# Interleaving the second-half output projection with the conv layernorm statistics, with explicit tensor-engine ordering and an earlier gate-modulation pass

A Trainium2 kernel in Tile, reviewed for correctness before it was run.

## The reference

~~~python
import math
import jax, jax.numpy as jnp
from jax import lax
import numpy as np
D_MODEL = 1024
BATCH = 1
SEQ = 1024
DEPTH = 2
MIX_WIDTH = D_MODEL
CONV_CH = MIX_WIDTH // 2
CONV_WIDTH = 31
SG_CH = MIX_WIDTH - CONV_CH
SG_HEADS = 4
SG_HEAD_DIM = SG_CH // SG_HEADS
SG_CHUNK = 128
IN_AB = 2 * CONV_CH + 2 * SG_CH
DIFF_HEAD_DIM = 64
DIFF_HEADS = D_MODEL // (2 * DIFF_HEAD_DIM)
Q_BLOCK = 128
N_BUCKETS = 32
MAX_DISTANCE = 128
D_FF = 4 * D_MODEL
N_EVEN = (DEPTH + 1) // 2
N_ODD = DEPTH // 2
RMS_EPS = 1e-6
LN_EPS = 1e-5
SUBLN_EPS = 1e-5
kernel_name = "hybrid_conv_gmlp_diffattn_adaln_encoder"
def rmsnorm(x, g, eps=RMS_EPS):
    xf = x.astype(jnp.float32)
    y = xf * lax.rsqrt(jnp.mean(xf * xf, axis=-1, keepdims=True) + eps)
    return (y * g.astype(jnp.float32)).astype(x.dtype)
def layernorm(x, g, b, eps=LN_EPS):
    xf = x.astype(jnp.float32)
    mu = jnp.mean(xf, axis=-1, keepdims=True)
    xc = xf - mu
    var = jnp.mean(xc * xc, axis=-1, keepdims=True)
    return (xc * lax.rsqrt(var + eps) * g.astype(jnp.float32) + b.astype(jnp.float32)).astype(x.dtype)
def modulate(h, shift, scale):
    return h * (1.0 + scale[:, None, :]) + shift[:, None, :]
def t5_bucket(rel):
    nb = N_BUCKETS // 2
    max_exact = nb // 2
    ret = jnp.where(rel > 0, nb, 0).astype(jnp.int32)
    n = jnp.abs(rel)
    nf = jnp.maximum(n, 1).astype(jnp.float32)
    large = max_exact + (jnp.log(nf / max_exact) / math.log(MAX_DISTANCE / max_exact)
                         * (nb - max_exact)).astype(jnp.int32)
    large = jnp.minimum(large, nb - 1)
    return ret + jnp.where(n < max_exact, n, large)
def conv_gmlp_mixer(h, w_in, conv_w, conv_b, conv_ln_g, conv_ln_b,
                    sg_ln_g, sg_ln_b, sg_w, sg_b, w_out):
    B, S, _ = h.shape
    z = h @ w_in
    a_val = z[..., :CONV_CH]
    a_gate = z[..., CONV_CH:2 * CONV_CH]
    z_sg = z[..., 2 * CONV_CH:]
    a = a_val * jax.nn.sigmoid(a_gate)
    pad = CONV_WIDTH // 2
    a = lax.conv_general_dilated(
        a, conv_w[:, None, :].astype(a.dtype), window_strides=(1,),
        padding=[(pad, pad)], dimension_numbers=('NWC', 'WIO', 'NWC'),
        feature_group_count=CONV_CH) + conv_b
    a = jax.nn.silu(layernorm(a, conv_ln_g, conv_ln_b))
    zs = jax.nn.gelu(z_sg, approximate=False)
    u = zs[..., :SG_CH]
    v = layernorm(zs[..., SG_CH:], sg_ln_g, sg_ln_b)
    v = v.reshape(B, S // SG_CHUNK, SG_CHUNK, SG_HEADS, SG_HEAD_DIM)
    v = jnp.einsum('gpq,bnqgc->bnpgc', sg_w, v) + sg_b.T[None, None, :, :, None]
    sg = u * v.reshape(B, S, SG_CH)
    return jnp.concatenate([a, sg], axis=-1) @ w_out
def diff_attention(h, w_qkv, lq1, lk1, lq2, lk2, subln_g, w_out, rel_bias, lambda_init):
    B, S, D = h.shape
    H, d = DIFF_HEADS, DIFF_HEAD_DIM
    q, k, v = jnp.split(h @ w_qkv, 3, axis=-1)
    q = q.reshape(B, S, H, 2, d) * (d ** -0.5)
    k = k.reshape(B, S, H, 2, d)
    v = v.reshape(B, S, H, 2 * d)
    f32 = jnp.float32
    lam = (jnp.exp(jnp.sum(lq1.astype(f32) * lk1.astype(f32)))
           - jnp.exp(jnp.sum(lq2.astype(f32) * lk2.astype(f32))) + lambda_init)
    nblk = S // Q_BLOCK
    q_blocks = jnp.moveaxis(q.reshape(B, nblk, Q_BLOCK, H, 2, d), 1, 0)
    key_pos = jnp.arange(S, dtype=jnp.int32)
    def block(args):
        qb, blk = args
        q_pos = blk * Q_BLOCK + jnp.arange(Q_BLOCK, dtype=jnp.int32)
        rel_idx = key_pos[None, :] - q_pos[:, None] + (S - 1)
        bias = jnp.transpose(jnp.take(rel_bias, rel_idx, axis=0), (2, 0, 1))
        logits = (jnp.einsum('bqhjd,bkhjd->bhjqk', qb, k).astype(f32)
                  + bias.astype(f32)[None, :, None])
        p = jax.nn.softmax(logits, axis=-1)
        attn = p[:, :, 0] - lam * p[:, :, 1]
        return jnp.einsum('bhqk,bkhe->bqhe', attn.astype(v.dtype), v)
    o = lax.map(block, (q_blocks, jnp.arange(nblk, dtype=jnp.int32)))
    o = jnp.moveaxis(o, 0, 1).reshape(B, S, H, 2 * d)
    o = rmsnorm(o, subln_g, SUBLN_EPS) * (1.0 - lambda_init)
    return o.reshape(B, S, D) @ w_out
def setup_inputs(seed: int = 0) -> dict:
    key = jax.random.key(seed)
    ks = iter(jax.random.split(key, 40))
    nrm = lambda shape, s: jax.random.normal(next(ks), shape, jnp.float32) * s
    gain = lambda shape: 1.0 + nrm(shape, 0.02)
    D = D_MODEL
    return {
        "x": nrm((BATCH, SEQ, D), 1.0),
        "c": nrm((BATCH, D), 1.0),
        "mix_norm_g": gain((DEPTH, D)),
        "mix_mod_w": nrm((DEPTH, D, 3 * D), 0.5 * D ** -0.5),
        "mix_mod_b": nrm((DEPTH, 3 * D), 0.02),
        "ab_w_in": nrm((N_EVEN, D, IN_AB), D ** -0.5),
        "conv_w": nrm((N_EVEN, CONV_WIDTH, CONV_CH), CONV_WIDTH ** -0.5),
        "conv_b": nrm((N_EVEN, CONV_CH), 0.02),
        "conv_ln_g": gain((N_EVEN, CONV_CH)),
        "conv_ln_b": nrm((N_EVEN, CONV_CH), 0.02),
        "sg_ln_g": gain((N_EVEN, SG_CH)),
        "sg_ln_b": nrm((N_EVEN, SG_CH), 0.02),
        "sg_w": nrm((N_EVEN, SG_HEADS, SG_CHUNK, SG_CHUNK), SG_CHUNK ** -0.5),
        "sg_b": nrm((N_EVEN, SG_HEADS, SG_CHUNK), 0.02),
        "ab_w_out": nrm((N_EVEN, MIX_WIDTH, D), MIX_WIDTH ** -0.5),
        "attn_w_qkv": nrm((N_ODD, D, 3 * D), D ** -0.5),
        "lam_q1": nrm((N_ODD, DIFF_HEAD_DIM), 0.1),
        "lam_k1": nrm((N_ODD, DIFF_HEAD_DIM), 0.1),
        "lam_q2": nrm((N_ODD, DIFF_HEAD_DIM), 0.1),
        "lam_k2": nrm((N_ODD, DIFF_HEAD_DIM), 0.1),
        "subln_g": gain((N_ODD, 2 * DIFF_HEAD_DIM)),
        "attn_w_out": nrm((N_ODD, D, D), D ** -0.5),
        "rel_bias_table": nrm((N_BUCKETS, DIFF_HEADS), 0.2),
        "mlp_norm_g": gain((DEPTH, D)),
        "mlp_mod_w": nrm((DEPTH, D, 3 * D), 0.5 * D ** -0.5),
        "mlp_mod_b": nrm((DEPTH, 3 * D), 0.02),
        "mlp_w1": nrm((DEPTH, D, D_FF), D ** -0.5),
        "mlp_w2": nrm((DEPTH, D_FF, D), D_FF ** -0.5),
        "final_norm_g": gain((D,)),
    }
def reference(x, c, mix_norm_g, mix_mod_w, mix_mod_b, ab_w_in, conv_w, conv_b,
              conv_ln_g, conv_ln_b, sg_ln_g, sg_ln_b, sg_w, sg_b, ab_w_out,
              attn_w_qkv, lam_q1, lam_k1, lam_q2, lam_k2, subln_g, attn_w_out,
              rel_bias_table, mlp_norm_g, mlp_mod_w, mlp_mod_b, mlp_w1, mlp_w2,
              final_norm_g):
    S = x.shape[1]
    c_act = jax.nn.silu(c)
    rel = jnp.arange(-(S - 1), S, dtype=jnp.int32)
    rel_bias = rel_bias_table[t5_bucket(rel)]
    for i in range(DEPTH):
        j = i // 2
        shift, scale, gate = jnp.split(c_act @ mix_mod_w[i] + mix_mod_b[i], 3, axis=-1)
        hdn = modulate(rmsnorm(x, mix_norm_g[i]), shift, scale)
        if i % 2 == 0:
            y = conv_gmlp_mixer(hdn, ab_w_in[j], conv_w[j], conv_b[j], conv_ln_g[j],
                                conv_ln_b[j], sg_ln_g[j], sg_ln_b[j], sg_w[j], sg_b[j],
                                ab_w_out[j])
        else:
            lambda_init = 0.8 - 0.6 * math.exp(-0.3 * i)
            y = diff_attention(hdn, attn_w_qkv[j], lam_q1[j], lam_k1[j], lam_q2[j],
                               lam_k2[j], subln_g[j], attn_w_out[j], rel_bias, lambda_init)
        x = x + gate[:, None, :] * y
        shift, scale, gate = jnp.split(c_act @ mlp_mod_w[i] + mlp_mod_b[i], 3, axis=-1)
        hdn = modulate(rmsnorm(x, mlp_norm_g[i]), shift, scale)
        x = x + gate[:, None, :] * (jnp.square(jax.nn.relu(hdn @ mlp_w1[i])) @ mlp_w2[i])
    return rmsnorm(x, final_norm_g)
_drawn_inputs = setup_inputs
def setup_inputs(seed=0):
    import zlib
    import numpy as np
    out = dict(_drawn_inputs(seed))
    spreads = {}
    factors = {'mix_norm_g': 8.0,
     'conv_b': 64.0,
     'conv_ln_g': 64.0,
     'conv_ln_b': 64.0,
     'sg_ln_g': 8.0,
     'sg_ln_b': 8.0,
     'sg_b': 8.0,
     'lam_q1': 3.654,
     'lam_q2': 5.672,
     'lam_k2': 4.53,
     'subln_g': 64.0,
     'rel_bias_table': 28.517,
     'mlp_norm_g': 4.735,
     'final_norm_g': 7.55}
    for name, (base, spread) in spreads.items():
        noise = np.random.default_rng([zlib.crc32(name.encode()), seed]).standard_normal(out[name].shape)
        drawn = base * np.exp(spread * noise) if base else spread * noise
        out[name] = __import__('jax').numpy.asarray(drawn.astype(out[name].dtype))
    for name, factor in factors.items():
        out[name] = (out[name] * factor).astype(out[name].dtype)
    return out
~~~

## The kernel before

This version passed the check below.

Parts that the change does not touch are left out, as marked.

~~~python
import math
from contextlib import ExitStack
import numpy as np
import concourse.bass as bass
import concourse.tile as tile
from concourse import mybir
from concourse._compat import with_exitstack
F32 = mybir.dt.float32
F32R = mybir.dt.float32r
AF = mybir.ActivationFunctionType
ALU = mybir.AluOpType
SB = bass.MemoryType.SB
PSUM = bass.MemoryType.PSUM
DRAM = bass.MemoryType.DRAM
P = 128
D = 1024
T = 1024
KT = D // P
C = 512
NC = T // C
H = 8
FF = 4096
NPH = 4
LAM_INIT = 0.8 - 0.6 * math.exp(-0.3)
RMS_EPS = 1e-6
LN_EPS = 1e-5
SUB_EPS = 1e-5
TAPS = 31
PAD = TAPS // 2
DVE_TAPS = 18
B_BUFS = 8
V_MIXG, V_MLPG, V_FING = 0, 16, 32
V_MODB = 40
V_CW = V_MODB + 96
V_CB = V_CW + 124
V_CLG, V_CLB = V_CB + 4, V_CB + 8
V_SLG, V_SLB = V_CB + 12, V_CB + 16
V_SUB = V_CB + 20
NV = V_SUB + 1
@with_exitstack
def trunk(ctx: ExitStack, tc: tile.TileContext, t_in, out):
    nc = tc.nc
    dve, act, pool, pe, sp = nc.vector, nc.scalar, nc.gpsimd, nc.tensor, nc.sync
    def f32(ap):
        return ap.bitcast(F32)
    def opened(**kw):
        return tc.tile_pool(reuse_waits="tile", **kw)
    const = ctx.enter_context(tc.tile_pool(name="const", bufs=1))
    dram = ctx.enter_context(tc.tile_pool(name="dram", bufs=1, space=DRAM))
    wp = ctx.enter_context(tc.tile_pool(name="wp", bufs=3))
    hp = ctx.enter_context(tc.tile_pool(name="hp", bufs=1))
    tmp = ctx.enter_context(tc.tile_pool(name="tmp", bufs=1))
    small = ctx.enter_context(tc.tile_pool(name="small", bufs=6))
    NOSYNC = mybir.DependencyInfo(mybir.DependencyClass.NoSync, mybir.DependencyReason.DATA)
    vec = const.tile([P, NV], F32, name="vec")
    mod = const.tile([P, 96], F32, name="mod")
    gA = const.tile([P, 32], F32, name="gA")
    ident = const.tile([P, P], F32, name="ident")
    ones_r = const.tile([P, P], F32R, name="ones_r")
    const.tile([P, 8], F32, name="fill")
    small.tile([P, 16], F32, name="fills", tag="fills", bufs=1)
    ctx.enter_context(tc.tile_pool(name="fillr", bufs=1, side="right")).tile([P, 24], F32, name="fillr")
    one = tmp.tile([P, P], F32, name="one", tag="sq", bufs=2)
    pool.memset(one, 1.0)
    dve.tensor_copy(out=ones_r, in_=one)
    ones = f32(ones_r)
    eps = const.tile([P, 2], F32, name="eps")
    eps_r, eps_l = eps[:, 0:1], eps[:, 1:2]
    pool.memset(eps_r, RMS_EPS)
    pool.memset(eps_l, LN_EPS)
    def load(dst, src):
        sp.dma_start(out=dst, in_=src)
    psb = []
    def bank():
        return psb[-1].tile([P, C], F32, name="ps", tag="mm")
    later = []
    def soon(fn, tiles=2):
        later.append([tiles, fn])
    def tick(n=1):
        for e in later:
            e[0] -= n
        while later and later[0][0] < 0:
            later.pop(0)[1]()
    def prep(src, own=None, eng=None):
        raw = wp.tile([P, D], F32, name="raw", tag="raw", bufs=3)
        load(raw, src)
        hi = (own or wp).tile([P, D], F32R, name="whi", tag="whi", bufs=1 if own else 3)
        lo = (own or wp).tile([P, D], F32R, name="wlo", tag="wlo", bufs=1 if own else 3)
        act.copy(out=hi, in_=raw)
        act.activation(out=lo, in_=f32(hi), func=AF.Copy, scale=-1.0)
        pool.dma_start(out=lo, in_=src, accum_op=ALU.add)
        return hi, lo
    class Stream:
        def __init__(self, srcs, ahead=2, eng=None):
            self.srcs, self.ahead, self.got, self.n, self.eng = srcs, ahead, {}, 0, eng
        def get(self, i):
            while self.n < min(len(self.srcs), i + 1 + self.ahead):
                self.got[self.n] = prep(self.srcs[self.n], eng=self.eng)
                self.n += 1
            return self.got[i]
    newest = [None]
    def mm3(ps, wh, wl, ah, al, first, last, resumed=False):
        pe.matmul(ps, wh, ah, start=first, stop=False, skip_group_check=resumed)
        pe.matmul(ps, wh, al, start=False, stop=False, skip_group_check=resumed)
        newest[0] = pe.matmul(ps, wl, ah, start=False, stop=last, skip_group_check=resumed)
    def kcol(k):
        return slice(k * P, (k + 1) * P)
    condp = ExitStack()
    cond = condp.enter_context(tc.tile_pool(name="cond", bufs=1, side="right"))
    cact = cond.tile([P, D], F32, name="cact")
    def mod_unit(d, n, after=None, raw=None):
        if raw is None:
            raw = cond.tile([P, D], F32, name="mraw", tag="mraw", bufs=2)
        load(raw, t_in["modw"][d, n])
        acc = mod[:, d * 24 + n:d * 24 + n + 1]
        i = dve.tensor_tensor_reduce(out=raw, in0=raw, in1=cact, op0=ALU.mult, op1=ALU.add,
                                     scale=1.0, scalar=0.0, accum_out=acc)
        if after is not None:
            tc.add_manual_dep(i.ins, after.ins.name, NOSYNC, reason="in the background")
    G_COL = [V_MIXG, V_MLPG, V_MIXG + 8, V_MLPG + 8]
    def mod_fin(d, n0, n1):
        cols = slice(d * 24 + n0, d * 24 + n1)
        vb = slice(V_MODB + d * 24 + n0, V_MODB + d * 24 + n1)
        dve.tensor_tensor(out=mod[:, cols], in0=mod[:, cols], in1=vec[:, vb], op=ALU.add)
        if 8 <= n0 < 16:
# ... lines 126 to 136 left out
    background = []
    def bg(n=1):
        for _ in range(n):
            if background:
                background.pop(0)()
    def queue_mod(d, groups, after=None):
        for n0 in groups:
            for n in range(n0, n0 + 8):
                background.append(lambda d=d, n=n: mod_unit(d, n, after or newest[0]))
            background.append(lambda d=d, n0=n0: mod_fin(d, n0, n0 + 8))
    def pin(after):
        t = act.preload_act_table_set("natural_log_exp_and_others")
        tc.add_manual_dep(t.ins, after.ins.name, NOSYNC, reason="table load")
        return t
    def rstd_of(ps, n, eps_t, width=C, after=None):
        v = tmp.tile([P, C], F32, name="v", tag="ht", bufs=3)[:, :width]
        dve.tensor_scalar(out=v, in0=ps, scalar1=1.0 / n, scalar2=eps_t, op0=ALU.mult, op1=ALU.add)
        return newton(v, ps, 1.0 / n, eps_t, width, after)
    def newton(v, src, scale, bias, width=C, after=None):
        ln = tmp.tile([P, C], F32, name="ln", tag="ln")[:, :width]
        with ExitStack() as st:
            if after is not None:
                st.enter_context(tc.issue_after(pin(after).ins))
            act.activation(out=ln, in_=src, func=AF.Ln, scale=scale, bias=bias)
        r = tmp.tile([P, C], F32, name="r", tag="r", bufs=2)[:, :width]
        act.activation(out=r, in_=ln, func=AF.Exp, scale=-0.5)
        t = ln
        dve.tensor_tensor(out=t, in0=r, in1=r, op=ALU.mult)
# ... lines 165 to 167 left out
    class Norm:
        def __init__(self):
            self.s, self.n, self.rstd = {}, {}, {}
        def add(self, c, xt, width=C):
            n = self.n[c] = self.n.get(c, 0) + 1
            sq = tmp.tile([P, C], F32, name="sq", tag="sq", bufs=2)[:, :width]
            act.activation(out=sq, in_=xt, func=AF.Square)
            if n == 1:
                self.s[c] = sq
            elif n == 2:
                ss = tmp.tile([P, C], F32, name="ss", tag="ss", bufs=2)[:, :width]
                dve.tensor_tensor(out=ss, in0=self.s[c], in1=sq, op=ALU.add)
                self.s[c] = ss
            else:
                dve.tensor_tensor(out=self.s[c], in0=self.s[c], in1=sq, op=ALU.add)
        def fin(self, c, width=C, pinned=False):
            ps = bank()[:, :width]
            last = pe.matmul(ps, ones, self.s[c], start=True, stop=True)
            self.rstd[c] = rstd_of(ps, D, eps_r, width, last if pinned else None)
        def h(self, c, m, xt, d):
            t = tmp.tile([P, C], F32, name="ht", tag="ht", bufs=3)
            dve.scalar_tensor_tensor(out=t, in0=xt, scalar=gcol(d, m), in1=self.rstd[c], op0=ALU.mult, op1=ALU.mult)
            if d % 2:
                hf = hp.tile([P, C], F32, name="hf", tag="h", bufs=32)
                act.activation(out=hf, in_=t, func=AF.Identity, bias=shift(d, m))
                return hf
            hh = hp.tile([P, C], F32R, name="hh", tag="h", bufs=32)
            hl = hp.tile([P, C], F32R, name="hl", tag="h", bufs=32)
            act.activation(out=hh, in_=t, func=AF.Identity, bias=shift(d, m))
            dve.scalar_tensor_tensor(out=hl, in0=t, scalar=shift(d, m), in1=f32(hh), op0=ALU.add, op1=ALU.subtract)
            return hh, hl
# ... lines 199 to 201 left out
    def open_x():
        st = ExitStack()
        xp = st.enter_context(opened(name="xp", bufs=1, side="right"))
        return st, [[xp.tile([P, C], F32, name=f"x{m}_{c}") for c in range(NC)] for m in range(KT)]
    xst, x = open_x()
    def load_x(c):
        for m in range(KT):
            load(x[m][c], t_in["xT"][m][:, c * C:(c + 1) * C])
    load(cact, bass.AP(t_in["c"].tensor, t_in["c"].offset, [[0, P], [1, D]]))
    csig = wp.tile([P, D], F32, name="raw", tag="raw", bufs=3)
    act.activation(out=csig, in_=cact, func=AF.Sigmoid)
    dve.tensor_tensor(out=cact, in0=cact, in1=csig, op=ALU.mult)
    load_x(0)
    load(vec, t_in["vec"])
    def upd(ps, d, m, c, xin=None):
        xo = x[m][c]
        dve.scalar_tensor_tensor(out=xo, in0=ps, scalar=gate(d, m), in1=xo if xin is None else xin,
                                 op0=ALU.mult, op1=ALU.add)
    def gemm(ps, w, acts, ks, c, first=True, last=True):
        wh, wl = w
        for k in ks:
            mm3(ps, wh[:, kcol(k)], wl[:, kcol(k)], acts[k][c][0], acts[k][c][1],
                first and k == ks[0], last and k == ks[-1])
    ks8 = list(range(KT))
    def project(get_w, acts, order, d, dn, pinned=False, part=None):
        nrm = Norm()
        hn = [[None] * NC for _ in range(KT)]
        if part is None:
            first, groups = 3, ([3, 4], [5, 6, 7])
            w = [get_w(m) for m in range(first)]
            for c in range(NC):
                po = [bank() for _ in range(first)]
                for k in order:
                    for m in range(first):
                        gemm(po[m], w[m], acts, [k], c, k == order[0], k == order[-1])
                for m in range(first):
                    upd(po[m], d, m, c)
        else:
            mid, (wh, wl) = part
            first, groups = len(mid), ([4], [5, 6, 7])
            k = order[-1]
            def finish(c):
                for m in range(first):
                    ps = bank()
                    mm3(ps, wh[:, kcol(m)], wl[:, kcol(m)], acts[k][c][0], acts[k][c][1], True, True)
                    upd(ps, d, m, c, mid[m][c])
        if not part:
            for m in range(first):
                nrm.add(0, x[m][0])
        for g in groups:
            w = [get_w(m) for m in g]
            for c in range(NC):
                if g[0] == 5 and c == 1:
                    for m in range(5):
                        nrm.add(1, x[m][1])
                for m, wm in zip(g, w):
                    tick()
                    ps = bank()
                    gemm(ps, wm, acts, order, c)
                    upd(ps, d, m, c)
                    if c == 0 or g[0] == 5:
                        nrm.add(c, x[m][c])
                if part and g == [4]:
                    finish(c)
                    if c == 0:
                        for m in range(first):
                            nrm.add(0, x[m][0])
                if g[0] == 5:
                    def ready(c=c):
                        nrm.fin(c, pinned=pinned and c == 0)
                        for m in range(KT):
                            hn[m][c] = nrm.h(c, m, x[m][c], dn)
                    soon(ready)
        return hn
    with opened(name="mix", bufs=1) as mp, ExitStack() as pst:
        first_ps = ExitStack()
        psb.append(first_ps.enter_context(opened(name="gps", bufs=8, space=PSUM)))
        nrm = Norm()
        for m in range(KT):
# ... lines 281 to 287 left out
        def mods(k):
            for n in (8 + k, k):
                mod_unit(0, n, raw=mp.tile([P, D], F32, name="mraw", tag="cv", bufs=6))
            mod_fin(0, 8 + k, 9 + k)
            mod_fin(0, k, k + 1)
        def part(m, c, k):
            if k == 0:
                gps[m][c] = bank()
            wh, wl = wg.get(k // 2)
            ws = slice((k % 2) * C + m * P, (k % 2) * C + (m + 1) * P)
            mm3(gps[m][c], wh[:, ws], wl[:, ws], h[k][c][0], h[k][c][1], k == 0, k == KT - 1)
        def block(k, c):
            h[k][c] = nrm.h(c, k, x[k][c], 0)
# ... lines 301 to 327 left out
        sgw = mp.tile([P, 512], F32, name="sgw")
        sgb = mp.tile([P, 4, P], F32, name="sgb")
        load(sgw, t_in["sgw"])
        load(sgb.rearrange("p a b -> p (a b)"),
             bass.AP(t_in["sgb"].tensor, t_in["sgb"].offset, [[0, P], [1, 512]]))
        load(ident, t_in["ident"])
        tb = small.tile([32, H], F32, name="tb", tag="tb", bufs=1)
        load(tb, t_in["tbl"])
        oh = [mp.tile([32, T], F32, name="oh", tag="pr", bufs=2) for _ in range(2)]
# ... lines 337 to 339 left out
        def glu(i, c, pg, pv):
            if c == 0:
                a = mp.tile([P, T + 2 * PAD], F32, name="ap", tag="ap", bufs=4)
                pool.memset(a[:, 0:PAD], 0.0)
                pool.memset(a[:, PAD + T:], 0.0)
                padded.append(a)
            sg = tmp.tile([P, C], F32, name="sg", tag="ht", bufs=3)
            act.activation(out=sg, in_=pg, func=AF.Sigmoid)
            dve.tensor_tensor(out=padded[i][:, PAD + c * C:PAD + (c + 1) * C], in0=pv, in1=sg, op=ALU.mult)
        for i in range(2):
# ... lines 350 to 353 left out
        cvps = pst.enter_context(opened(name="cvps", bufs=1, space=PSUM))
        psb.append(psum)
        tsp = dram.tile([H, 2048], F32, name="tsp")
        tsr = [dram.tile([P, 2048], F32, name=f"tsr{j}") for j in range(2)]
        for j in range(4):
            js = slice(j * C, (j + 1) * C)
            ps = bank()
            pe.matmul(ps[0:H, :], tb, oh[j // 2][:, (j % 2) * C:(j % 2 + 1) * C], start=True, stop=True)
            trow = tmp.tile([H, C], F32, name="trow", tag="sq", bufs=2)
            act.activation(out=trow, in_=ps[0:H, :], func=AF.Copy, scale=-1.0)
            load(tsp[:, js], trow)
        lv = tmp.tile([P, 4, 64], F32, name="lv", tag="ss", bufs=2)
        load(lv.rearrange("p a b -> p (a b)"), bass.AP(t_in["lam"].tensor, t_in["lam"].offset, [[0, P], [1, 256]]))
        ls = small.tile([P, 2], F32, name="ls", tag="ls", bufs=1)
        nlam = const.tile([P, 1], F32, name="nlam")
        for j in range(2):
            dve.tensor_tensor_reduce(out=lv[:, 2 * j, :], in0=lv[:, 2 * j, :], in1=lv[:, 2 * j + 1, :], op0=ALU.mult,
                                     op1=ALU.add, scale=1.0, scalar=0.0, accum_out=ls[:, j:j + 1])
        act.activation(out=ls, in_=ls, func=AF.Exp)
        dve.tensor_scalar(out=nlam, in0=ls[:, 1:2], scalar1=ls[:, 0:1], scalar2=-LAM_INIT, op0=ALU.subtract, op1=ALU.add)
        subg = const.tile([P, 1], F32, name="subg")
        dve.tensor_scalar(out=subg, in0=vcol(V_SUB), scalar1=1.0 - LAM_INIT, scalar2=None, op0=ALU.mult)
        wa = Stream([t_in["wa"][j] for i in (2, 3) for j in (4 + i, i)])
        for i in (2, 3):
            wgt, wvl = wa.get(2 * i - 4), wa.get(2 * i - 3)
            for c in range(NC):
                pg, pv = bank(), bank()
                gemm(pg, wgt, h, ks8, c)
                gemm(pv, wvl, h, ks8, c)
                glu(i, c, pg, pv)
        mr = ctx.enter_context(ExitStack())
        mrp = mr.enter_context(opened(name="mixr", bufs=1, side="right"))
        wv = Stream([t_in["wv"][i] for _ in range(NC) for i in range(4)], ahead=1)
        vg = []
        mv = small.tile([P, 8, 2], F32, name="mv", tag="mv", bufs=1)
        vr = small.tile([P, 8], F32, name="vr", tag="vr", bufs=1)
        for c in range(NC):
            vps = [bank() for _ in range(4)]
            for j in range(4):
                wh, wl = wv.get(4 * c + j)
                for t in range(4):
                    for k in (2 * j, 2 * j + 1):
                        hh, hl = h[k][c]
                        tok = slice(t * P, (t + 1) * P)
                        wc = slice((k % 2) * C, (k % 2 + 1) * C)
                        mm3(vps[t], hh[:, tok], hl[:, tok], wh[:, wc], wl[:, wc], k == 0, k == KT - 1)
            for t in range(4):
                g = mrp.tile([P, C], F32, name="vg", tag="vg", bufs=8)
                act.activation(out=g, in_=vps[t], func=AF.Gelu)
                st6 = small.tile([P, 6], F32, name="st6", tag="st6", bufs=2)
                dve.bn_stats(out=st6, in_=g)
                dve.bn_aggr(out=mv[:, 4 * c + t, :], in_=st6)
                vg.append(g)
        act.activation(out=vr, in_=mv[:, :, 1], func=AF.Ln, bias=eps_l)
        act.activation(out=vr, in_=vr, func=AF.Exp, scale=-0.5)
        vv = small.tile([P, 8], F32, name="vv", tag="vv", bufs=1)
        vt = small.tile([P, 8], F32, name="vt", tag="vt", bufs=1)
# ... lines 411 to 415 left out
        for t in range(8):
            act.activation(out=vg[t], in_=vg[t], func=AF.Identity, scale=vr[:, t:t + 1], bias=vt[:, t:t + 1])
        ps = bank()
        pe.matmul(ps, ones, sgw, start=True, stop=True)
        for g in range(4):
            dve.scalar_tensor_tensor(out=sgb[:, g, :], in0=ps[:, g * P:(g + 1) * P], scalar=vcol(V_SLB + g),
# ... lines 422 to 424 left out
        def gating(g):
            for c in range(NC):
                pm = bank()
                for n in range(4):
                    pe.matmul(pm[:, n * P:(n + 1) * P], vg[c * 4 + n][:, g * P:(g + 1) * P],
                              sgw[:, g * P:(g + 1) * P], start=n == 0, stop=n == 3)
                tt = tmp.tile([P, C], F32, name="tt", tag="ht", bufs=3)
# ... lines 432 to 436 left out
        for g in range(4):
            w = wu.get(g)
            us = []
            for c in range(NC):
                pu = bank()
                gemm(pu, w, h, ks8, c)
                u = mrp.tile([P, C], F32, name="u", tag="u", bufs=8)
                act.activation(out=u, in_=pu, func=AF.Gelu)
                us.append(u)
            zs.append(us)
            if g == 2:
                gating(0)
# ... lines 449 to 452 left out
        def htile():
            return (hp.tile([P, C], F32R, name="zh", tag="h", bufs=32),
                    hp.tile([P, C], F32R, name="zl", tag="h", bufs=32))
# ... lines 456 to 464 left out
        nrm = Norm()
        def project_half(half, c, i):
            w = wu.get(4 + 4 * (1 - half) + i)
            for m in (2 * (i % 4), 2 * (i % 4) + 1):
                tick()
                ps = bank()
                for k in range(4):
                    ws = kcol((m % 2) * 4 + k)
                    mm3(ps, w[0][:, ws], w[1][:, ws], *z[4 * half + k][c], k == 0, k == 3)
                upd(ps, 0, m, c)
                if half == 0:
                    nrm.add(c, x[m][c])
        queue_mod(0, [16])
        bg(100)
        for i in range(4):
            for c in range(NC):
                project_half(1, c, i)
        acc = []
        for i in range(4):
            a = padded[i]
            a1 = mp.tile([P, T], F32, name="a1", tag="cv", bufs=6)
            def cw(w):
                return vcol(V_CW + w * 4 + i)
            act.activation(out=a1, in_=a[:, DVE_TAPS:DVE_TAPS + T], func=AF.Copy, scale=cw(DVE_TAPS))
            for w in range(DVE_TAPS + 1, TAPS):
                pr = mp.tile([P, T], F32, name="pr", tag="pr", bufs=2)
                act.activation(out=pr, in_=a[:, w:w + T], func=AF.Copy, scale=cw(w))
                conv_end = pool.tensor_tensor(out=a1, in0=a1, in1=pr, op=ALU.add)
            ca = cvps.tile([P, T], F32, name="ca", tag="ca")
            dve.tensor_scalar(out=ca, in0=a[:, 0:T], scalar1=cw(0), scalar2=vcol(V_CB + i), op0=ALU.mult, op1=ALU.add)
            for w in range(1, DVE_TAPS):
                dve.scalar_tensor_tensor(out=ca, in0=a[:, w:w + T], scalar=cw(w), in1=ca, op0=ALU.mult, op1=ALU.add)
            dve.tensor_tensor(out=a1, in0=ca, in1=a1, op=ALU.add)
            acc.append(a1)
        rs = []
        for c in range(NC):
            with tc.high_priority(offset=600):
                cs = slice(c * C, (c + 1) * C)
                pmean = bank()
                for i in range(4):
                    pe.matmul(pmean, ones, acc[i][:, cs], start=i == 0, stop=i == 3)
                pvar = bank()
                for i in range(4):
                    y = acc[i][:, cs]
                    dve.scalar_tensor_tensor(out=y, in0=pmean, scalar=-1.0 / 512, in1=y, op0=ALU.mult, op1=ALU.add)
                    sq = tmp.tile([P, C], F32, name="sq", tag="sq", bufs=2)
                    act.activation(out=sq, in_=y, func=AF.Square)
                    last = pe.matmul(pvar, ones, sq, start=i == 0, stop=i == 3)
            rs.append(rstd_of(pvar, 512, eps_l, after=last if c == 0 else None))
        queue_mod(1, [8, 0], conv_end)
        queue_mod(1, [16])
        for c in range(NC):
            cs = slice(c * C, (c + 1) * C)
            for i in range(4):
                y = acc[i][:, cs]
                dve.tensor_tensor(out=y, in0=y, in1=rs[c], op=ALU.mult)
                sg = tmp.tile([P, C], F32, name="sg", tag="ht", bufs=3)
                act.activation(out=sg, in_=y, func=AF.Sigmoid, scale=vcol(V_CLG + i), bias=vcol(V_CLB + i))
                act.activation(out=y, in_=y, func=AF.Identity, scale=vcol(V_CLG + i), bias=vcol(V_CLB + i))
                dve.tensor_tensor(out=y, in0=y, in1=sg, op=ALU.mult)
                z[i][c] = htile()
                split(*z[i][c], y)
        bg(18)
        h = [[None] * NC for _ in range(KT)]
        for c, seq in ((0, (0, 1, 2, 3)), (1, (3, 2, 1, 4))):
            for i in seq:
                project_half(0, c, i)
            def ready(c=c):
                nrm.fin(c, pinned=c == 0)
# ... lines 534 to 536 left out
    UP = ("X1", "Z", "Y1", "X2", "Y2", "X3", "X4")
    DOWN = ("X1", "Y1", "X2", "Y2", "X3", "Z", "X4")
    LAST_USE = {"Y2": 0, "X3": 2, "X4": 3}
    def mlp(l, d, nxt):
        with opened(name="mlp", bufs=1) as mp, opened(name="mlpps", bufs=4, space=PSUM) as psum:
            psb.append(psum)
            nrm = Norm()
            f = [[hp.tile([P, C], F32, name="f", tag="h", bufs=32) for c in range(NC)] for m in range(KT)]
            tt = [t[:, k, :] for t in [mp.tile([P, 2, C], F32, name="t", tag="b", bufs=B_BUFS) for _ in range(2)]
                  for k in range(2)]
            raw = {}
            def fetch(g, q):
                if g == 2 * NPH:
                    return
                for u in range(2):
                    if q == 0 or (q, u) == (1, 0):
                        t = wp.tile([P, D], F32, name="raw", tag="raw", bufs=3)
                    else:
                        t = mp.tile([P, D], F32, name="raw", tag=f"raw{q}{u}")
                    load(t, t_in["wm"][l, g, q, u])
                    raw[g, q, u] = t
            def left(g, p, u):
# ... lines 559 to 568 left out
                hi = wp.tile([P, D], F32R, name="whi", tag="whi", bufs=3)
                lo = wp.tile([P, D], F32R, name="wlo", tag="wlo", bufs=3)
                split(hi, lo, src)
                return hi, lo
            def right(g, p, k, c1):
                b = mp.tile([P, 2, C], F32R, name="b", tag="b", bufs=B_BUFS)
                kept = tsp_mlp[UP.index(p), k] if g % 2 == 0 else None
                if kept is not None and g:
                    load(f32(b.rearrange("p a b -> p (a b)")), kept)
                else:
                    make_right(b, g, p, k, c1)
                    if kept is not None:
                        load(kept, f32(b.rearrange("p a b -> p (a b)")))
                return b[:, 0, :], b[:, 1, :]
            def make_right(bt, g, p, k, c1):
# ... lines 584 to 591 left out
                elif p == "X3":
                    src = tmp.tile([P, C], F32, name="t3", tag="ht", bufs=3)
# ... lines 594 to 597 left out
            def relu2(t, src):
                act.activation(out=t, in_=src, func=AF.Relu)
                act.activation(out=t, in_=t, func=AF.Square)
            def up_done(p, i, ps):
                (c11, c12), (c21, c22) = f[i], f[4 + i]
# ... lines 603 to 616 left out
            def finish():
                j, hw = len(steps) - 1, C // 2
                for m in range(4):
                    act.activation(out=x[m][1], in_=x[m][1], func=AF.Copy, scale=vcol(V_FING + m))
                stats = [None] * 2
                sqs = [mp.tile([P, 4, hw], F32, name="sqs", tag=f"raw2{half}") for half in range(2)]
                def cols(half):
                    return slice(half * hw, (half + 1) * hw)
                def product(half, u):
                    hs, pair = cols(half), (2 * u, 2 * u + 1)
                    ps = {i: bank()[:, hs] if half else banks["X", i][:, hs] for i in pair}
                    for k in range(4):
                        for i in pair:
                            ws = slice((i % 2) * C + k * P, (i % 2) * C + (k + 1) * P)
                            mm3(ps[i], lw[j, u][0][:, ws], lw[j, u][1][:, ws], *(b[:, hs] for b in rw[j, k]),
                                half == 1 and k == 0, k == 3, half == 0)
                    for i in pair:
                        o = x[4 + i][1][:, hs]
                        dve.scalar_tensor_tensor(out=o, in0=ps[i], scalar=gate(d, 4 + i), in1=o,
                                                 op0=ALU.mult, op1=ALU.add)
                        act.activation(out=sqs[half][:, i, :], in_=o, func=AF.Square)
                        if i == 0:
                            stats[half] = psum.tile([P, C], F32, name="stat", tag="X")[:, :hw]
                            pe.matmul(stats[half], ones, nrm.s[1][:, hs], start=True, stop=False)
                        pe.matmul(stats[half], ones, sqs[half][:, i, :], start=False, stop=i == 3)
                        act.activation(out=o, in_=o, func=AF.Copy, scale=vcol(V_FING + 4 + i))
                def output(half, r):
                    ys = [mp.tile([P, 4, hw], F32, name="y", tag=f"raw{q}1") for q in (1, 3)]
                    for m in range(KT):
# ... lines 646 to 648 left out
                        if m % 2:
                            ms = slice(m % 4 - 1, m % 4 + 1)
                            load(out[m - 1:m + 1, :, C + half * hw:C + (half + 1) * hw].rearrange("m p t -> p m t"),
                                 y[:, ms, :])
                product(0, 0)
                product(0, 1)
                product(1, 0)
                r0 = rstd_of(stats[0], D, eps_r, hw)
                product(1, 1)
                output(0, r0)
                output(1, rstd_of(stats[1], D, eps_r, hw))
            def c1_of(g):
                return 1 if g == 2 * NPH - 1 else 0
# ... lines 662 to 666 left out
            for j, (g, p) in enumerate(steps):
                c1 = c1_of(g)
                if l == 1 and j == len(steps) - 1:
                    tick(9)
                    finish()
                    break
                if j == 1:
                    with tc.high_priority(offset=200):
                        tick(9)
                ahead = steps[j + 1] if j + 1 < len(steps) else None
# ... lines 677 to 688 left out
                for u in range(2):
                    tick()
                    pair = (2 * u, 2 * u + 1)
                    if p in ("X1", "Y1", "Z"):
                        for i in pair:
                            banks[p[0], i] = psum.tile([P, C], F32, name="ps", tag="X" if p == "X1" else "mm")
                    for k in range(4):
                        for i in pair:
                            ws = slice((i % 2) * C + k * P, (i % 2) * C + (k + 1) * P)
                            wh, wl = lw[j, u]
                            mm3(banks[p[0], i], wh[:, ws], wl[:, ws], *rw[j, k],
# ... lines 700 to 721 left out
    tsp_mlp = dram.tile([len(UP), 4, P, 2 * C], F32, name="tspl")
    queue_mod(2, [8, 0, 16])
    queue_mod(3, [8, 0, 16])
    xsp = dram.tile([KT, NC, P, C], F32, name="xsp")
# ... lines 726 to 731 left out
    osp = dram.tile([H, 2, P, T], F32, name="osp")
    sed = dram.tile([H, NC, 4, P], F32, name="sed")
# ... lines 734 to 738 left out
    if True:
        ws = Stream([t_in["wqkv"][m] for hd in range(H) for m in (8 + hd, hd, 16 + hd)], ahead=1)
        SC = -(64 ** -0.5)
        QUOTA = [(2, 3, 0, 0), (2, 2, 2, 1)] * 4
        QUOTA_LAST = [(2, 2, 0, 0), (2, 2, 1, 1)] * 3 + [(0, 2, 0, 0), (0, 4, 0, 0)]
        UNITS = (((0, 0), (1, 0), (2, 0), (0, 1), (1, 1), (2, 1)), ((0, 0), (0, 1), (1, 0), (2, 0), (1, 1), (2, 1)))
        def qkv(hd):
            K = [ap.tile([P, T], F32R, name=f"K{j}", tag="K", bufs=4) for j in range(2)]
            Vh = ap.tile([P, KT, P], F32R, name="Vh", tag="V", bufs=4)
            Vl = ap.tile([P, KT, P], F32R, name="Vl", tag="V", bufs=4)
            Q = [None] * NC
            res = (K, Q, Vh, Vl)
            yield res
            for which, c in UNITS[hd > 0]:
# ... lines 753 to 760 left out
                with tc.high_priority(offset=300):
# ... lines 762 to 766 left out
                    elif which == 1:
                        qs = [ap.tile([P, C], F32R, name="Q", tag="Q", bufs=10) for _ in range(4)]
# ... lines 769 to 778 left out
                    else:
                        vT = tmp.tile([P, C], F32, name="vT", tag="ss", bufs=2)
# ... lines 781 to 787 left out
        class Head:
            def __init__(self, hd, K, Q, Vh, Vl):
                self.hd, self.K, self.Q, self.V = hd, K, Q, (Vh, Vl)
                self.B = apr.tile([P, 1920], F32, name="B", tag="B", bufs=2)
# ... lines 792 to 794 left out
            def softmax(self, qb, fill=None, between=0):
                c, qs = qb // 4, slice((qb % 4) * P, (qb % 4 + 1) * P)
                win = self.B[:, 896 - P * qb:896 - P * qb + T]
                E, s = [], small.tile([P, 2], F32, name="s", tag="s")
                for j in range(2):
                    if j and fill:
                        fill(between)
                    S = psum.tile([P, T], F32, name="S", tag="S", bufs=2)
# ... lines 803 to 806 left out
                    L = apr.tile([P, T], F32, name="L", tag="E", bufs=4)
                    mn = small.tile([P, 1], F32, name="mn", tag="mn")
# ... lines 809 to 812 left out
                if qb % 4 == 0:
                    self.se = small.tile([P, 4], F32, name="se", tag="se", bufs=3)
                r = small.tile([P, 1], F32, name="rs", tag="rs")
# ... lines 816 to 823 left out
            def turn(self, qb, E):
                if qb % 2 == 0:
                    self.A = [apr.tile([P, KT, 256], F32R, name="AT", tag=f"AT{i}", bufs=1) for i in range(2)]
                pt = psum.tile([P, KT, P], F32, name="pt", tag="T", bufs=1)
# ... lines 828 to 831 left out
            def values(self, qb):
                c, pr = qb // 4, (qb % 4) // 2
                if pr == 0:
                    self.osb = tmp.tile([P, C], F32, name="osb", tag="ss", bufs=2)
# ... lines 836 to 845 left out
            def norm(self, c, osb):
                hd = self.hd
                sq = tmp.tile([P, C], F32, name="sq", tag="sq", bufs=2)
# ... lines 849 to 851 left out
                w = tmp.tile([P, C], F32, name="w", tag="sq", bufs=2)
                load(w, bass.AP(sed.tensor, sed[hd, c].offset, [[0, P], [1, C]]))
                v = tmp.tile([P, C], F32, name="v", tag="ht", bufs=3)
# ... lines 855 to 857 left out
                if hd == H - 1:
                    o[hd][c] = (hp.tile([P, C], F32R, name="oh", tag="h", bufs=32),
                                hp.tile([P, C], F32R, name="ol", tag="h", bufs=32))
                    split(*o[hd][c], osb)
                else:
                    oh = tmp.tile([P, C], F32R, name="oh", tag="ht", bufs=3)
                    ol = tmp.tile([P, C], F32R, name="ol", tag="ht", bufs=3)
# ... lines 865 to 869 left out
        def early():
            yield None
            def fetch(hd, c):
                th = hp.tile([P, C], F32R, name="th", tag="h", bufs=32)
                tl = hp.tile([P, C], F32R, name="tl", tag="h", bufs=32)
# ... lines 875 to 880 left out
            for m in range(4):
                t = ap.tile([P, T], F32, name="xm", tag="K" if m < 2 else "V", bufs=4)
# ... lines 883 to 913 left out
        for hd in range(H):
# ... lines 915 to 920 left out
            for qb in range(8):
                E = head.E
# ... lines 923 to 952 left out
    with opened(name="wops", bufs=8, space=PSUM) as psum:
        psb.append(psum)
        raw = wp.tile([P, 4, P], F32, name="raw", tag="raw", bufs=3)
        for m in range(4):
            load(raw[:, m, :], t_in["wo1"][m][:, kcol(KT - 1)])
        w7h = wp.tile([P, 4 * P], F32R, name="whi", tag="whi", bufs=3)
        w7l = wp.tile([P, 4 * P], F32R, name="wlo", tag="wlo", bufs=3)
# ... lines 960 to 1020 left out
def kernel(**inputs):
# ... lines 1022 to 1025 left out
    for name, v in _layout(inputs).items():
        v = np.ascontiguousarray(v)
        arrays["in_" + name] = v
        t_in[name] = nc.dram_tensor("in_" + name, v.shape, mybir.dt.from_np(v.dtype), kind="ExternalInput").ap()
    out = nc.dram_tensor("out_T", (KT, P, T), F32, kind="ExternalOutput").ap()
# ... lines 1031 to 1036 left out
~~~

## The change

The gated half of the first mixer's output projection is split into three groups. They fill the tensor engine around the mean and variance matmuls of the convolution's layernorm, so the engine does not idle while the vector and scalar engines centre and square the data. No-sync ordering edges (`follow`, `behind`) pin the sequence projection, means, projection, variances, projection, and replace the `high_priority` block. The gate part of the first modulation moves up to just after the GLU products, and the next modulation now starts behind the centring step.

~~~diff
--- before.py
+++ after.py
@@ -97,11 +97,16 @@
             while self.n < min(len(self.srcs), i + 1 + self.ahead):
                 self.got[self.n] = prep(self.srcs[self.n], eng=self.eng)
                 self.n += 1
             return self.got[i]
-    newest = [None]
+    newest, behind = [None], [None]
+    def follow(i, other):
+        tc.add_manual_dep(i.ins, other.ins.name, NOSYNC, reason="order")
     def mm3(ps, wh, wl, ah, al, first, last, resumed=False):
-        pe.matmul(ps, wh, ah, start=first, stop=False, skip_group_check=resumed)
+        i = pe.matmul(ps, wh, ah, start=first, stop=False, skip_group_check=resumed)
+        if behind[0] is not None:
+            follow(i, behind[0])
+            behind[0] = None
         pe.matmul(ps, wh, al, start=False, stop=False, skip_group_check=resumed)
         newest[0] = pe.matmul(ps, wl, ah, start=False, stop=last, skip_group_check=resumed)
     def kcol(k):
         return slice(k * P, (k + 1) * P)
@@ -380,8 +385,10 @@
                 pg, pv = bank(), bank()
                 gemm(pg, wgt, h, ks8, c)
                 gemm(pv, wvl, h, ks8, c)
                 glu(i, c, pg, pv)
+        queue_mod(0, [16])
+        bg(100)
         mr = ctx.enter_context(ExitStack())
         mrp = mr.enter_context(opened(name="mixr", bufs=1, side="right"))
         wv = Stream([t_in["wv"][i] for _ in range(NC) for i in range(4)], ahead=1)
         vg = []
@@ -473,13 +480,12 @@
                     mm3(ps, w[0][:, ws], w[1][:, ws], *z[4 * half + k][c], k == 0, k == 3)
                 upd(ps, 0, m, c)
                 if half == 0:
                     nrm.add(c, x[m][c])
-        queue_mod(0, [16])
-        bg(100)
-        for i in range(4):
-            for c in range(NC):
-                project_half(1, c, i)
+        halves = [(c, i) for i in range(4) for c in range(NC)]
+        for c, i in halves[:4]:
+            project_half(1, c, i)
+        halfway = newest[0]
         acc = []
         for i in range(4):
             a = padded[i]
             a1 = mp.tile([P, T], F32, name="a1", tag="cv", bufs=6)
@@ -495,24 +501,34 @@
             for w in range(1, DVE_TAPS):
                 dve.scalar_tensor_tensor(out=ca, in0=a[:, w:w + T], scalar=cw(w), in1=ca, op0=ALU.mult, op1=ALU.add)
             dve.tensor_tensor(out=a1, in0=ca, in1=a1, op=ALU.add)
             acc.append(a1)
-        rs = []
+        rs, pvar = [], []
         for c in range(NC):
-            with tc.high_priority(offset=600):
-                cs = slice(c * C, (c + 1) * C)
-                pmean = bank()
-                for i in range(4):
-                    pe.matmul(pmean, ones, acc[i][:, cs], start=i == 0, stop=i == 3)
-                pvar = bank()
-                for i in range(4):
-                    y = acc[i][:, cs]
-                    dve.scalar_tensor_tensor(out=y, in0=pmean, scalar=-1.0 / 512, in1=y, op0=ALU.mult, op1=ALU.add)
-                    sq = tmp.tile([P, C], F32, name="sq", tag="sq", bufs=2)
-                    act.activation(out=sq, in_=y, func=AF.Square)
-                    last = pe.matmul(pvar, ones, sq, start=i == 0, stop=i == 3)
-            rs.append(rstd_of(pvar, 512, eps_l, after=last if c == 0 else None))
-        queue_mod(1, [8, 0], conv_end)
+            pmean = bank()
+            for i in range(4):
+                last = pe.matmul(pmean, ones, acc[i][:, c * C:(c + 1) * C], start=i == 0, stop=i == 3)
+                if c == 0 and i == 0:
+                    follow(last, halfway)
+            for i in range(4):
+                y = acc[i][:, c * C:(c + 1) * C]
+                centred = dve.scalar_tensor_tensor(out=y, in0=pmean, scalar=-1.0 / 512, in1=y, op0=ALU.mult, op1=ALU.add)
+        behind[0] = last
+        for c, i in halves[4:6]:
+            project_half(1, c, i)
+        for c in range(NC):
+            pvar.append(bank())
+            for i in range(4):
+                sq = tmp.tile([P, C], F32, name="sq", tag="sq", bufs=2)
+                act.activation(out=sq, in_=acc[i][:, c * C:(c + 1) * C], func=AF.Square)
+                last = pe.matmul(pvar[c], ones, sq, start=i == 0, stop=i == 3)
+                if c == 0 and i == 0:
+                    follow(last, newest[0])
+            rs.append(rstd_of(pvar[c], 512, eps_l, after=last if c == 0 else None))
+        behind[0] = last
+        for c, i in halves[6:]:
+            project_half(1, c, i)
+        queue_mod(1, [8, 0], centred)
         queue_mod(1, [16])
         for c in range(NC):
             cs = slice(c * C, (c + 1) * C)
             for i in range(4):
~~~

## The check

The check is the build for the chip, then a run in the instruction-level simulator with its race detector on. The run must end, and the outputs must be finite and agree with the reference within bounds. The ways it can end:

A. it passes
B. a data race: two accesses to the same memory (SBUF, PSUM or DRAM) that nothing orders, a PSUM bank conflict among them
C. a semaphore race: a wait that different increments can meet, or an increment or clear that is not ordered with a wait and can change what the wait sees
D. deadlock or hang: instructions wait on each other for ever, whether the build finds the cycle, the simulator stops, or the run times out
E. NaN or inf turns up in an output or on the way
F. wrong values: finite, but they differ from the reference by more than the check allows
G. a read of memory that was never written or still holds another tile's data, or an access out of bounds
H. the build refuses the kernel: no space, an operand or instruction that the hardware rules do not allow, or a check of the builder such as low-precision accumulation
I. the chip stops the program with an error

## The review, before the run

**Dependency direction.** Each new edge points from an earlier instruction in the code to a later one.
- The first `pmean` matmul follows `halfway`, the last matmul of `halves[:4]`.
- `behind[0] = last` makes the next `mm3` follow the last `pmean` matmul.
- The first `pvar` matmul follows `newest[0]`, by then the last matmul of `halves[4:6]`.
- The second `behind` puts `halves[6:]` after the last `pvar` matmul.

Data edges also run forward, so a cycle could come only from slots. `mm3` clears `behind[0]` after use, and both settings are consumed by the next `project_half`. Only the first matmul carries the edge, but the rest of its bank accumulates after it and later banks of tag `mm` are first written in code order.

**PSUM slots, tag `mm`.** The code order is now 8 projection banks, `pmean` ×2, 4 projection banks, `pvar` ×2, 4 projection banks.
- Each projection bank is drained by `upd` before the next `bank()`.
- Each `pmean` is read by four centring operations before the next bank is taken.
- Each `pvar[c]` is fully read inside `rstd_of` before `pvar[1]` is taken; keeping the handles in a list adds no accessor.
- Code-order liveness is therefore one bank, whatever the pool's hidden size. `ca` sits in its own pool.

**Weight slots, `whi`/`wlo`, 3 each.** `halves` lists the same (c, i) order as the old nested loop, so `wu.get` is called in the same sequence. With the default `ahead=2`, `get(6)` prepares tile 8, which takes the slot of tile 5. Tile 5 is last used at (1,1), inside `halves[:4]`. `get(7)` prepares tile 9, which needs tile 6, finished in `halves[4:6]`. The hidden `wu` definition is unchanged.

**Scratch tags.** `sq` has 2 buffers, and each square is consumed by the next `pvar` matmul. `r` has 2 buffers, and `rs[0]` and `rs[1]` both live until the z loop. `halves[6:]` now lies between, but `half == 1` skips `nrm.add` and allocates neither `r` nor `sq`. `ln` and `ht` are used as before. `acc` still holds four `cv` tiles of six.

**In-place centring.** `y` is written after the last matmul of its `pmean`, which reads the same columns. Square reads it afterwards, and the z loop reads it later still. Tile tracks all of these as real dependencies, and the NoSync edges replace none of them: both ends of each new PE edge touch different banks on one in-order engine.

**Moved modulation.** `queue_mod(0, [16]); bg(100)` runs after the GLU gemms, so `newest[0]` is set. `cact`, `vec` and the `cond` pool exist, and `mraw` has 2 buffers with one tile live at a time. `mod_fin(0, 16, 24)` still precedes every `upd(ps, 0, ...)` in the code, so `gate` columns are written before use. `queue_mod(1, [8, 0], centred)` passes a vector instruction with the same `.ins` handle that `mod_unit` already uses, and `bg(18)` still drains exactly 18 entries before `nrm.h` needs them.

**Python scope.** Reusing `c` and `i` at function level is harmless: `cw` is called inside its own loop, and the queued lambdas bind their arguments. `conv_end` is left unused.

**Numerics.** `x` still receives half 1 and then half 0. The mean, the variance, the scale `-1.0 / 512` and the operands are unchanged. The activation table pin is still tied to the last `pvar` matmul of c = 0.

**Least trusted place.** The ordering chain through `behind` deserves the least trust. Projection work now waits on the whole convolution, so anything in the convolution that needed `halves[4:]` would deadlock. The convolution reads `padded`, `vec`, `cv`, `pr` and `ca`, and none of these comes from the projection. A pending `tick()` callback could intrude, but `z[4..7]` must already exist before the first `project_half`, so nothing it needs can be waiting there.

Chances: A 89%, B 2%, C 1%, D 4%, E 0.5%, F 1%, G 1%, H 1%, I 0.5%.

Forecast: A

## The result

The version passed the check. It also gave the right result on a Trainium2 chip.

## Which parts matter

Each of these was run through the same check:

- the change without its part at lines 384 to 384 (from `mr = ctx.enter_context(ExitStack())`) of the kernel before: read memory that it had not written, or went out of bounds ("RuntimeError: Attempt to read data for sbuf tensor mod_73 (id: 7) accessed memory that's uninitialized")
- the change without its part at lines 499 to 514 (from `rs = []`) of the kernel before: gave wrong values ("output 0 (1, 1024, 1024): relative error 9.386e-01 (under 2e-2 is asked for); farthest at (0, 318, 146): -41.88947296142578 for 23.054866790771484")

## Why

The change cuts one loop into three pieces, moves one call earlier and adds scheduling edges. Each part holds for a different reason.

**Coverage of the split loop.** `halves` keeps the old order, `[(c, i) for i in range(4) for c in range(NC)]`, which is eight pairs. The slices `halves[:4]`, `halves[4:6]` and `halves[6:]` take 4 + 2 + 2 of them, each once. `project_half` adds into `x[m][c]` through `upd`, so a dropped pair leaves a residual without one contribution and raises no error.

The run without lines 499 to 514 shows this. The old statistics came back, but only `halves[:4]` ran. The pairs with `i` equal to 2 and 3 were missing, so `m` from 4 to 7 lost the gated half. The result was finite and wrong, with relative error 9.386e-01.

**The moved modulation.** `queue_mod(0, [16])` and `bg(100)` now stand after the GLU products and are gone from just before the projection. They are the only printed writer of `mod` columns 16 to 23, which belong to `d` equal to 0. `upd(ps, 0, m, c)` needs `gate(0, m)`; that these columns hold the gate is inferred, because the definition of `gate` is left out.

Without the earlier call, the simulator reported `mod_73` as uninitialized. The delete and the insert therefore belong together. At the new place `newest[0]` is already set by the gemms, so `after or newest[0]` names an instruction that comes earlier in the code.

**The ordering edges.** In code order the chain is:
1. `halves[:4]`
2. the `pmean` matmuls
3. `halves[4:6]`
4. the `pvar` matmuls
5. `halves[6:]`

Each `follow` puts a later instruction after an earlier one in the schedule, and `mm3` clears `behind[0]` after one use. Data and slots run the same way. With the default `ahead=2`, `get(6)` prepares tile 8 in the slot of tile 5, last read in `halves[:4]`. `get(7)` prepares tile 9 in the slot of tile 6, last read in `halves[4:6]`. Swapped arguments in `follow` would have made the first `pmean` matmul a holder for `halfway`, which stands before it (not run).

**Banks and scratch.** Each `pmean` is read by its four centring operations before the next `bank()`. Each `pvar[c]` is read inside `rstd_of` before the next one is taken. `rs[0]` and `rs[1]` fill both `r` buffers until the z loop has read them, if `newton` returns its `r` tile (its last lines are left out). `halves[6:]` lies between, but with `half == 1` it skips `nrm.add`, and its own printed lines take no `r`. A third `rstd_of` call there would have asked for a buffer still needed later (not run).

**In-place centring.** The matmuls into `pmean` read the same columns of `acc[i]` that `y` overwrites, and the `Square` reads them afterwards. These are data accesses that the framework tracks. The NoSync edges replace none of them.

**What the evidence does not settle.** Neither partial run removes only the `follow` and `behind` edges, so whether any of them is needed for the result is not shown. By reading they shape the schedule alone. Nothing shown measures the speed. The size of the `mm` pool, the `wu` definition and the pending `tick()` callbacks are in left-out lines.

## On a chip

The chip result was right, so nothing is left open about values for that run; how the new interleaving affects time is not shown. The check's race detector also looks for PSUM bank conflicts, which matter on a chip: the Trainium skill's page "PSUM — Partial Sum Buffer" says the hardware does not arbitrate two engines on one bank and quadrant but raises an error, and that colliding accesses can return or leave wrong data.

## The review in hindsight

The forecast was right. The deciding step was the walk in code order: "8 projection banks, `pmean` ×2, 4 projection banks, `pvar` ×2, 4 projection banks". It shows at once that all sixteen projection banks are still there and that one live bank is enough; the paragraph on dependency direction shows that every new edge runs forward. The weight-slot count, tile 8 on tile 5 and tile 9 on tile 6, argues against a slot deadlock, given the default `ahead=2`.

The paragraph on the moved modulation also named what the first partial run confirms: the `gate` columns are written before use because the deleted call stands again at an earlier place.

One small gap is that the review never says outright that the three slices cover all eight pairs. It leaves that to the bank count, although a missing slice is the fault the second partial run shows to be finite and wrong.

## What to carry to other kernels

When a loop is cut into slices that run at separate places, add up the slices against the full trip list: a dropped slice of an accumulating update can give finite wrong values, as the second partial run shows. When a producer call is moved, check that the delete and the insert both stand and that the new place comes before the first reader; without the insert, the run read memory that was never written.
